# A change to a kernel

A Trainium2 kernel in Tile. Each change is traced through the code before it is run; then its result is given, and at the end why.

## The inputs

From the reference program:

~~~python
D_MODEL = 1024
BATCH = 1
SEQ = 256
DEPTH = 1
PLE_DIM = 256
MIX_WIDTH = D_MODEL
HG_WIDTH = D_MODEL // 2
HG_HEADS = 4
HG_DK = HG_WIDTH // HG_HEADS
HG_DV = HG_WIDTH // HG_HEADS
HG_CHUNK = 64
SB_WIDTH = MIX_WIDTH - HG_WIDTH
SB_HEADS = 8
SB_DH = SB_WIDTH // SB_HEADS
SB_BLOCK = 128
D_FF = -(-8 * D_MODEL // (3 * 256)) * 256
IN_COLS = 4 * HG_WIDTH + 3 * SB_WIDTH
EPS = 1e-6
D_MIX = D_MODEL
D_LRU = D_MIX // 2
LRU_HEADS = 8
LRU_HEAD_DIM = D_LRU // LRU_HEADS
CONV_WIDTH = 4
LRU_C = 8.0
D_GLA = D_MIX - D_LRU
GLA_HEADS = 4
GLA_DV = D_GLA // GLA_HEADS
GLA_DK = GLA_DV // 2
GLA_GATE_RANK = 16
GLA_GATE_NORM = 16.0
GLA_CHUNK = 64
N_GROUPS = 4
EXPERTS_PER_GROUP = 8
N_EXPERTS = N_GROUPS * EXPERTS_PER_GROUP
TOP_K = 2
D_EXPERT = D_MODEL // 2
MOE_BLOCK = 256
D_IN_PROJ = 2 * D_LRU + 2 * GLA_HEADS * GLA_DK + 2 * D_GLA + GLA_GATE_RANK
_drawn_inputs = setup_inputs
def setup_inputs(seed=0):
    out = dict(first_inputs(seed))
    for name, value in second_inputs(seed + 1).items():
        if name != "x":
            out[name + "_2"] = value
    return out
def setup_inputs(seed=0):
    import zlib
    import numpy as np
    out = dict(_drawn_inputs(seed))
    spreads = {}
    factors = {'conv_b_2': 3.393,
     'lru_br_2': 23.312,
     'lru_bi_2': 7.56,
     'gla_ba_2': 8.0,
     'b_coarse_2': 28.581,
     'b_fine_2': 8.0}
    for name, (base, spread) in spreads.items():
        noise = np.random.default_rng([zlib.crc32(name.encode()), seed]).standard_normal(out[name].shape)
        drawn = base * np.exp(spread * noise) if base else spread * noise
        out[name] = __import__('jax').numpy.asarray(drawn.astype(out[name].dtype))
    for name, factor in factors.items():
        out[name] = (out[name] * factor).astype(out[name].dtype)
    return out
~~~

## The kernel

This version passes the check below. Parts that the changes do not touch are left out, as marked.

~~~python
from contextlib import ExitStack
import concourse.bass as bass
import concourse.tile as tile
from concourse import mybir
from concourse._compat import with_exitstack
F32 = mybir.dt.float32
F32R = mybir.dt.float32r
BF16 = mybir.dt.bfloat16
I32 = mybir.dt.int32
AF = mybir.ActivationFunctionType
ALU = mybir.AluOpType
AX = mybir.AxisListType
PSUM = bass.MemoryType.PSUM
SP = mybir.EngineType.SP
P = 128
EPS = 1e-6
NEG = -1e30
N_EXP = 32
MAXPOS = 40
N_STATIC = 3
MIN_PAIRS = 5
@with_exitstack
def blocks_kernel(ctx: ExitStack, tc: tile.TileContext, d, out, dbg=None):
    nc = tc.nc
    dbg = dbg or (lambda name, ap: None)
    V, S, G, T = nc.vector, nc.scalar, nc.gpsimd, nc.tensor
    def pool(stack, name, bufs=1, **kw):
        return stack.enter_context(tc.tile_pool(name=name, bufs=bufs, reuse_waits="tile", **kw))
    const = pool(ctx, "const")
    res = pool(ctx, "res", 2)
    small = pool(ctx, "small", 4)
    ps = pool(ctx, "ps", 8, space=PSUM)
    dram = ctx.enter_context(tc.tile_pool(name="dram", bufs=1, space=bass.MemoryType.DRAM))
    mod_d = dram.tile([1, 6144], F32, name="mod_d")
    st1 = ctx.enter_context(ExitStack())
    big = pool(st1, "big", 2)
    rows = pool(st1, "rows", 3)
    uid = [0]
    def nm(s):
        uid[0] += 1
        return f"{s}_{uid[0]}"
    def pst():
        return ps.tile([P, 512], F32, tag="ps", name=nm("ps"))
    def fl(t):
        return t.rearrange("p a t -> p (a t)")
    def kview(w):
        return w.rearrange("(j p) c -> p j c", p=P)
    raw_p = pool(st1, "wraw", 4)
    spl_p = pool(st1, "wspl", 2)
# ... lines 50 to 55 left out
    HQ, HF, HI, HG, SQ, SK, SV = range(7)
    def plan_in(*which):
        for i, g in which:
            c0 = 512 * i + 256 * g
            plan.append((("in", i, g), w_in[:, :, c0:c0 + 256], [8, 256], True))
    def plan_mod(*chunks):
        for c in chunks:
            for k in range(2):
                plan.append((("mod", c, k), w_ada[:, 4 * k:4 * k + 4, 512 * c:512 * c + 512], [4, 512], False))
    def plan_cols(key, w, c0s):
        for c0 in c0s:
            plan.append(((key, c0), w[:, :, c0:c0 + 256], [8, 256], True))
    SLABS = ((SQ, 0), (SK, 0), (SQ, 1), (SK, 1), (SV, 0), (SV, 1), (HI, 0), (HI, 1), (HG, 0), (HG, 1))
# ... lines 69 to 73 left out
    MOD_B, MOD_C, MOD_D = (6, 7), (8, 9), (10, 11)
# ... lines 75 to 89 left out
    raws, parts = {}, {}
    def split(hi, lo, src, lo_eng=None):
        S.copy(hi, src)
        if lo_eng is None:
            lo_eng = V
        lo_eng.tensor_tensor(lo, src, hi.bitcast(F32), op=ALU.subtract)
    def advance(n_load, n_split):
        while st["loaded"] < min(n_load, len(plan)):
            key, src, shape, _ = plan[st["loaded"]]
            r = raw_p.tile([P] + shape, F32, tag="raw", name=nm("raw"))
            nc.sync.dma_start(r, src)
            raws[key] = r
            st["loaded"] += 1
        while st["split"] < min(n_split, len(plan)):
            key, src, shape, two = plan[st["split"]]
            if two:
                hi = spl_p.tile([P] + shape, F32R, tag="whi", name=nm("whi"))
                lo = spl_p.tile([P] + shape, F32R, tag="wlo", name=nm("wlo"))
                split(hi, lo, raws[key])
                parts[key] = (hi, lo)
            else:
                parts[key] = raws[key]
            st["split"] += 1
    def take(*key):
        assert plan[st["taken"]][0] == key, (plan[st["taken"]][0], key)
        st["taken"] += 1
        advance(st["taken"] + 4, st["taken"] + 1)
        return parts.pop(key)
    x0 = res.tile([P, 2, 1024], F32, tag="res", name="x0")
    xin = d["x"][0].rearrange("(a p) f -> p a f", p=P)
    for a in range(2):
        nc.sync.dma_start(x0[:, a, :], xin[:, a, :])
    def bcast_row(src, pl=None, eng=None, n=1024):
        t = (pl or rows).tile([P, n], F32, tag="row", name=nm("row"))
        (eng or nc.sync).dma_start(t, src.partition_broadcast(P))
        return t
    w_pre = bcast_row(d["attn_pre_norm"][0])
    advance(3, 0)
    ident = const.tile([P, P], F32, name="ident")
    ones = const.tile([P, P], F32, name="ones")
    G.memset(ones, 1.0)
    G.affine_select(out=ident, in_=ones, compare_op=ALU.is_equal, fill=0.0, base=0,
                    pattern=[[-1, P]], channel_multiplier=1)
    sel4 = big.tile([P, 8, 32], F32, name="sel4", bufs=1)
# ... lines 134 to 136 left out
    vec = const.tile([64, P], F32, name="vec")
    vcols = {}
    r0 = 0
    def vchunks(ap):
        return ap.rearrange("(a p) -> a p", p=P)
    vsrc = [
        ("gam", d["hg_lower_gamma"].rearrange("r (a p) -> (r a) p", p=P), 8),
# ... lines 144 to 151 left out
    for name, src, n in vsrc:
        nc.sync.dma_start(vec[r0:r0 + n, :], src)
        vcols[name] = (r0, n)
        r0 += n
    col = const.tile([P, 64], F32, name="col")
    def vcol(name, i=0, n=1):
        a = vcols[name][0] + i
        return col[:, a:a + n]
    def rsqrt_cols(ss, n, inv):
        m = small.tile([P, n], F32, tag=f"rm{n}", name=nm("rm"))
        V.tensor_scalar(m, ss, inv, EPS, op0=ALU.mult, op1=ALU.add)
        ti = small.tile([P, n], I32, tag=f"ri{n}", name=nm("ri"))
        V.tensor_scalar(ti, m.bitcast(I32), 1, None, op0=ALU.logical_shift_right)
        y = small.tile([P, n], F32, tag=f"ry{n}", name=nm("ry"))
        V.tensor_scalar(y.bitcast(I32), ti, -1.0, float(0x5F3759DF), op0=ALU.mult, op1=ALU.add)
        t = small.tile([P, n], F32, tag=f"rt{n}", name=nm("rt"))
        for _ in range(3):
            V.tensor_tensor(t, y, y, op=ALU.mult)
            V.tensor_tensor(t, t, m, op=ALU.mult)
            V.tensor_scalar(t, t, -0.5, 1.5, op0=ALU.mult, op1=ALU.add)
            V.tensor_tensor(y, y, t, op=ALU.mult)
        return y
    class SumSq:
        def __init__(self, c):
            self.c = c
            self.ss = small.tile([P, 2, c], F32, tag=f"ssq{c}", name=nm("ssq"))
        def add(self, a, i, src, junk):
            S.activation(junk, src, AF.Square, accum_out=self.ss[:, a, i:i + 1])
        def rsqrt(self, n):
            s2 = self.ss[:, :, 0]
            if self.c > 1:
                s2 = small.tile([P, 2], F32, tag="ss2", name=nm("ss2"))
                V.tensor_reduce(s2, self.ss, axis=AX.X, op=ALU.add)
            return rsqrt_cols(s2, 2, 1.0 / n)
    def transposed(src):
        hi = big.tile([P, 8, 256], F32R, tag="uTh", name=nm("uTh"), bufs=1)
        lo = big.tile([P, 8, 256], F32R, tag="uTl", name=nm("uTl"), bufs=1)
        for j in range(0, 8, 2):
            pt = pst()
            for k in range(2):
                for a in range(2):
                    T.transpose(pt[:, k * 256 + a * P:k * 256 + (a + 1) * P],
                                src[:, a, (j + k) * P:(j + k + 1) * P], ident)
            h = fl(hi[:, j:j + 2, :])
            S.copy(h, pt)
            V.tensor_tensor(fl(lo[:, j:j + 2, :]), pt, h.bitcast(F32), op=ALU.subtract)
        return hi, lo
    def scaled(u, src, rs):
        V.tensor_scalar(u[:, 0, :], src[:, 0, :], rs[:, 0:1], None, op0=ALU.mult)
        S.activation(u[:, 1, :], src[:, 1, :], AF.Copy, scale=rs[:, 1:2])
    def mm3(o, l, r, start, stop):
        T.matmul(o, l[0], r[0], start=start, stop=False)
        T.matmul(o, l[0], r[1], start=False, stop=False)
        T.matmul(o, l[1], r[0], start=False, stop=stop)
    def fm_half(o, w, u, m):
        for j in range(8):
            mm3(o[:, m * 256:(m + 1) * 256],
                (w[0][:, j, m * P:(m + 1) * P], w[1][:, j, m * P:(m + 1) * P]),
                (u[0][:, j, :], u[1][:, j, :]), j == 0, j == 7)
    def fm_pair(o, w, u):
        for m in range(2):
            fm_half(o, w, u, m)
    def tm_half(o, w, u, a, js=range(8)):
        js = list(js)
        for j in js:
            mm3(o[:, a * 256:(a + 1) * 256],
                (u[0][:, j, a * P:(a + 1) * P], u[1][:, j, a * P:(a + 1) * P]),
                (w[0][:, j, :], w[1][:, j, :]), j == js[0], j == js[-1])
    def tm_pair(o, w, u, js=range(8)):
        for a in range(2):
            tm_half(o, w, u, a, js)
    def drain(g):
        for _ in g:
            pass
    def weave(main, fill, every=1, count=1):
        for i, _ in enumerate(main):
            if i % every == every - 1:
                for _ in range(count):
                    next(fill, None)
    ssx = SumSq(1)
    with tc.tile_pool(name="n0", bufs=1, reuse_waits="tile") as n0:
        u = n0.tile([P, 2, 1024], F32, name="u0")
        xw = n0.tile([P, 2, 1024], F32, name="xw0")
        for a in range(2):
            ssx.add(a, 0, x0[:, a, :], u[:, a, :])
            V.tensor_tensor(xw[:, a, :], x0[:, a, :], w_pre, op=ALU.mult)
        scaled(u, xw, ssx.rsqrt(1024))
        uT = transposed(u)
    o_stack = ExitStack()
    op_ = pool(o_stack, "op")
    oT_hi = op_.tile([P, 8, 256], F32R, name="oT_hi")
    oT_lo = op_.tile([P, 8, 256], F32R, name="oT_lo")
    mix_stack = ExitStack()
    mp = pool(mix_stack, "mix")
    mp2 = pool(mix_stack, "mix2", 2)
    it_t = mp.tile([P, P], I32, name="it_t")
    G.iota(it_t, [[1, P]], base=0, channel_multiplier=0)
    it_s = mp.tile([P, P], I32, name="it_s")
    G.iota(it_s, [[0, P]], base=0, channel_multiplier=1)
    xor = mp.tile([P, P], I32, name="xor")
    V.tensor_tensor(xor, it_t, it_s, op=ALU.bitwise_xor)
# ... lines 253 to 256 left out
    while h < P:
        lmask[h] = mp.tile([P, P], I32, name=f"lm{h}")
        V.tensor_scalar(lmask[h], xor, float(h), None, op0=ALU.is_ge)
        h *= 2
    identb = mp.tile([P, P], BF16, name="identb")
    V.tensor_copy(identb, ident)
    negm = mp.tile([P, P], BF16, name="negm")
    G.memset(negm, 0.0)
    G.affine_select(out=negm, in_=negm, compare_op=ALU.is_gt, fill=NEG, base=0,
                    pattern=[[-1, P]], channel_multiplier=1)
    rst_sb = mp.tile([P, 386], F32, name="rst_sb")
# ... lines 268 to 270 left out
    Gs2 = [mp.tile([P, 3, 129], F32, name=f"Gs{r}") for r in range(2)]
# ... lines 272 to 274 left out
    f = [mp.tile([P, 2, 256], F32, name=f"f{g}") for g in range(2)]
    KR = [mp.tile([P, 2, 256], F32, name=f"KR{g}") for g in range(2)]
    QD = [mp.tile([P, 2, 256], F32, name=f"QD{g}") for g in range(2)]
    q0 = [mp.tile([P, 2, 256], F32, name=f"q0{g}") for g in range(2)]
    for g in range(2):
        pf = pst()
        fm_pair(pf, take("in", HF, g), uT)
        if g == 0:
            vps = pst()
            T.transpose(vps[:, :64], vec, ident[:64, :64])
            V.tensor_copy(col, vps[:, :64])
            gm = mp.tile([P, 12], F32, name="gm")
# ... lines 287 to 290 left out
            lb = mp.tile([P, 8], F32, name="lb")
# ... lines 292 to 295 left out
            c32 = const.tile([P, 8, 32], F32, name="c32")
            cs = small.tile([P, 8], F32, tag="cs", name="cs", bufs=1)
# ... lines 298 to 301 left out
        S.activation(fl(KR[g]), pf, AF.Sigmoid, scale=-1.0)
        for m in range(2):
            hh = 2 * g + m
            V.tensor_scalar(f[g][:, m, :], f[g][:, m, :], lb[:, 4 + hh:5 + hh], lb[:, hh:hh + 1],
                            op0=ALU.mult, op1=ALU.add)
            V.tensor_scalar(KR[g][:, m, :], KR[g][:, m, :], lb[:, 4 + hh:5 + hh], None, op0=ALU.mult)
        pq = pst()
        fm_pair(pq, take("in", HQ, g), uT)
        sq = mp2.tile([P, 512], F32, tag="sq", name=nm("sq"))
        S.activation(sq, pq, AF.Sigmoid)
        V.tensor_tensor(fl(q0[g]), sq, pq, op=ALU.mult)
        V.tensor_tensor(fl(QD[g]), fl(q0[g]), fl(f[g]), op=ALU.mult)
    sqT = mp.tile([P, 4, 256], F32, name="sqT")
    skT = mp.tile([P, 4, 256], F32, name="skT")
    sv = mp.tile([P, 2, 512], F32, name="sv")
    vi = mp.tile([P, 2, 512], F32, name="vi")
    sg = mp.tile([P, 4, 256], F32, name="sg")
    Sd = [mp.tile([P, 4, P], F32, name=f"Sd{g}") for g in range(2)]
    So = mp.tile([P, 4, P], F32, name="So")
    def slabs():
        for g in range(2):
            for dst, i in ((sqT, SQ), (skT, SK)):
                pp = pst()
                w = take("in", i, g)
                for m in range(2):
                    fm_half(pp, w, uT, m)
                    yield
                S.copy(fl(dst[:, 2 * g:2 * g + 2, :]), pp)
        mods = modulation(range(6))
        for dst, i in ((sv, SV), (vi, HI)):
            for g in range(2):
                pp = pst()
                w = take("in", i, g)
                for a in range(2):
                    tm_half(pp, w, uT, a)
                    yield
                S.copy(dst[:, :, 256 * g:256 * g + 256], pp.rearrange("p (a c) -> p a c", a=2))
                next(mods)
                yield
                next(mods)
        for g in range(2):
# ... lines 343 to 347 left out
            sq = mp2.tile([P, 512], F32, tag="sq", name=nm("sq"))
# ... lines 349 to 356 left out
    def hgrn_levels():
        for g in range(2):
# ... lines 359 to 364 left out
            V.tensor_tensor(Sd[g], pp.rearrange("p (b t) -> p b t", b=4),
                            ident.unsqueeze(1).to_broadcast([P, 4, P]), op=ALU.mult)
            yield
        TOT = [fl(f[0]), fl(f[1])]
        for lev in range(7):
            h = 1 << lev
            nb = 512 // (2 * h)
            for g in range(2):
# ... lines 373 to 390 left out
                if h < 64:
                    nt = mp.tile([P, nb], F32, name=nm("tot"), tag=f"tot{h}_{g}")
# ... lines 393 to 396 left out
        for hh in range(4):
            g, m = divmod(hh, 2)
            T.matmul(pp[:, hh * P:(hh + 1) * P], KR[g][:, m, 0:P], QD[g][:, m, P:2 * P],
                     start=True, stop=True)
        S.copy(fl(So), pp)
        yield
    ssq = small.tile([P, 2, 2, 2], F32, tag="ssqm", name="ssqm", bufs=1)
    def sq_cols(which, g, src):
        sq = mp2.tile([P, 512], F32, tag="sq", name=nm("sq"))
        S.activation(sq, src, AF.Square)
        pc = pst()
        for a in range(2):
            for m in range(2):
                T.matmul(pc[:, 2 * a:2 * a + 2], sq[:, m * 256 + a * P:m * 256 + (a + 1) * P],
                         ones[:, 0:2], start=m == 0, stop=m == 1)
        V.tensor_copy(ssq[:, which, :, g], pc[:, :4].rearrange("p (a c) -> p a c", c=2)[:, :, 0])
    def hgrn_out():
        for g in range(2):
# ... lines 415 to 422 left out
            og = mp2.tile([P, 512], F32, tag="sq", name=nm("og"))
# ... lines 424 to 429 left out
    def sb_scores():
        for hp in range(4):
# ... lines 432 to 441 left out
            for r in range(2):
                z = zs[r][:, :384]
                be = mp2.tile([P, 384], F32, tag="be", name=nm("be"))
# ... lines 445 to 447 left out
                E = mp2.tile([P, 3, 129], F32, tag="E", name=nm("E"), bufs=1)
# ... lines 449 to 454 left out
            for r in range(2):
# ... lines 456 to 458 left out
                at = mp2.tile([P, 384], F32, tag="AT", name=nm("AT"))
# ... lines 460 to 486 left out
    MG = ((0, 4), (4, 12))
    mps = {}
    def modulation(chunks):
        for c in chunks:
# ... lines 491 to 500 left out
            part = big.tile([P, 512], F32, tag="part", name=nm("part"), bufs=1)
# ... lines 502 to 504 left out
            if c == hi_c - 1:
# ... lines 506 to 508 left out
                mrow = big.tile([8, 512], F32, tag="mrow", name=nm("mrow"), bufs=1)
                gmat = big.tile([8, 512], F32, tag="gmat", name=nm("gmat"), bufs=1)
# ... lines 511 to 513 left out
                one = small.tile([8, 1], F32, tag="one", name=nm("one"))
# ... lines 515 to 518 left out
            yield
    def mod_row(n, pl=None):
        i = mod_names.index(n)
        return bcast_row(mod_d[0, 1024 * i:1024 * i + 1024], pl)
    def chain(*gs):
        for g in gs:
            yield from g
    def both(main, tail):
        for s in main:
            next(tail, None)
            yield s
        for s in tail:
            yield s
# ... lines 532 to 536 left out
    s4 = small.tile([P, 4], F32, tag="s4", name="s4", bufs=1)
# ... lines 538 to 546 left out
    mixt = mop.tile([P, 2, 1024], F32, name="mixt")
    ssm = SumSq(4)
    for cb in range(4):
# ... lines 550 to 553 left out
        cs_ = slice(256 * cb, 256 * cb + 256)
        for a in range(2):
# ... lines 556 to 559 left out
            junk = mop2.tile([P, 256], F32, tag="jk", name=nm("jk"))
# ... lines 561 to 566 left out
    rs = ssm.rsqrt(1024)
    h1 = res.tile([P, 2, 1024], F32, tag="res", name="h1")
    ssh = SumSq(1)
    hw = mop.tile([P, 2, 1024], F32, name="hw")
# ... lines 571 to 585 left out
    hid_hi = fp.tile([P, 22, 256], F32R, name="hid_hi")
    hid_lo = fp.tile([P, 22, 256], F32R, name="hid_lo")
    def gate_up(i):
        pg = pst()
        fm_pair(pg, take("gu", 256 * i), uT)
        pu = pst()
        fm_pair(pu, take("gu", 2816 + 256 * i), uT)
        sl = fp2.tile([P, 512], F32, tag="sl", name=nm("sl"))
        S.activation(sl, pg, AF.Silu)
        V.tensor_tensor(sl, sl, pu, op=ALU.mult)
        split(fl(hid_hi[:, 2 * i:2 * i + 2, :]), fl(hid_lo[:, 2 * i:2 * i + 2, :]), sl)
    for i in range(3):
        gate_up(i)
    bd = [c2.tile([P, 4, P], F32, name=f"bd{i}") for i in range(2)]
# ... lines 600 to 604 left out
    wa2 = c2.tile([16, 256], F32, name="wa2")
    nc.sync.dma_start(wa2, d["gla_wa2_2"][0])
    gn_row = c2.tile([P, P], F32, name="gn_row")
    nc.sync.dma_start(gn_row, d["gla_gnorm_2"][0].partition_broadcast(P))
    wl = c2.tile([P, 8, 16], F32, name="wl")
    nc.sync.dma_start(wl, w_in2[:, :, 2560:2576])
    wlh = c2.tile([P, 8, 16], F32R, name="wlh")
    wll = c2.tile([P, 8, 16], F32R, name="wll")
    split(wlh, wll, wl, V)
    rst_gl = c2.tile([P, 512], F32, name="rst_gl")
    G.memset(rst_gl, 1.0)
    G.memset(rst_gl.rearrange("p (c i) -> p c i", i=64)[:, :, 0:1], 0.0)
    gmask = c2.tile([P, P], I32, name="gmask")
# ... lines 618 to 621 left out
    lm = c2.tile([P, 12], F32, name="lm")
# ... lines 623 to 630 left out
    wr = const.tile([P, 8, 36], F32, name="wr")
    nc.sync.dma_start(wr[:, :, 0:4], kview(d["w_coarse_2"][0]))
    nc.sync.dma_start(wr[:, :, 4:36], kview(d["w_fine_2"][0]))
    br = const.tile([1, 36], F32, name="br")
    nc.sync.dma_start(br[:, 0:4], d["b_coarse_2"])
    nc.sync.dma_start(br[:, 4:36], d["b_fine_2"])
    sut = const.tile([P, P], F32, name="sut")
    G.affine_select(out=sut, in_=ones, compare_op=ALU.is_gt, fill=0.0, base=0,
                    pattern=[[1, P]], channel_multiplier=-1)
    iot = const.tile([P, P], F32, name="iot")
    G.iota(iot, [[1, P]], base=0, channel_multiplier=0, allow_small_or_imprecise_dtypes=True)
    desc = const.tile([P, 36], F32, name="desc")
    G.iota(desc[:, 0:32], [[-1, 32]], base=32, channel_multiplier=0, allow_small_or_imprecise_dtypes=True)
    G.iota(desc[:, 32:36], [[-1, 4]], base=4, channel_multiplier=0, allow_small_or_imprecise_dtypes=True)
    qx = const.tile([P, 4], F32, name="qx")
# ... lines 646 to 650 left out
    evm = const.tile([P, P], F32, name="evm")
    V.tensor_copy(evm, qx[:, 1:2].to_broadcast([P, P]))
    NP = MAXPOS // 2
    off = const.tile([P, NP], F32, name="off")
# ... lines 655 to 658 left out
    p_sb = fp.tile([P, 2, 256], F32, name="p_sb")
# ... lines 660 to 671 left out
    for a in range(2):
        for n in range(2):
            junk = fp2.tile([P, 512], F32, tag="sl", name=nm("jk"))
            ssy.add(a, n, acc[a][n], junk)
    pT = [fp.tile([P, 2, 256], F32R, name=f"pT{i}") for i in range(2)]
    pt = pst()
# ... lines 678 to 681 left out
    V.tensor_tensor(fl(pT[1]), pt, fl(pT[0]).bitcast(F32), op=ALU.subtract)
    rs = ssy.rsqrt(1024)
    h2 = res.tile([P, 2, 1024], F32, tag="res", name="h2")
# ... lines 685 to 694 left out
    pps = pp1.tile([P, 2, 1024], F32, name="pps")
    for a in range(2):
        for n in range(2):
            po = pst()
            for k in range(2):
                mm3(po, (pT[0][:, k, a * P:(a + 1) * P], pT[1][:, k, a * P:(a + 1) * P]),
                    (wpp[0][:, k, 512 * n:512 * n + 512], wpp[1][:, k, 512 * n:512 * n + 512]),
                    k == 0, k == 1)
            S.copy(pps[:, a, 512 * n:512 * n + 512], po)
    drain(modulation(MOD_C))
    hT = transposed(h2)
    ffn.close()
    dbg("h2", h2)
    x2 = res.tile([P, 2, 1024], F32, tag="res", name="x2")
    xA = pp1.tile([P, 2, 1024], F32, name="xA")
    rowA, rowB = mod_row("A1"), mod_row("B1")
    ss2 = SumSq(4)
    for cb in range(4):
        w = take("pg", 256 * cb)
        po = pst()
        tm_pair(po, w, hT)
        sgm = pp2.tile([P, 2, 256], F32, tag="sgm", name=nm("sgm"))
        S.activation(fl(sgm), po, AF.Sigmoid)
        cs_ = slice(256 * cb, 256 * cb + 256)
        V.tensor_tensor(sgm, sgm, pps[:, :, cs_], op=ALU.mult)
        V.tensor_tensor(x2[:, :, cs_], sgm, h2[:, :, cs_], op=ALU.add)
        for a in range(2):
            ss2.add(a, cb, x2[:, a, cs_], sgm[:, a, :])
        G.tensor_tensor(xA[:, :, cs_], x2[:, :, cs_], rowA[:, cs_].unsqueeze(1).to_broadcast([P, 2, 256]),
                        op=ALU.mult)
    dbg("x2", x2)
    modD = modulation(MOD_D)
    next(modD)
    rs = ss2.rsqrt(1024)
    for a in range(2):
        V.scalar_tensor_tensor(xA[:, a, :], xA[:, a, :], rs[:, a:a + 1], rowB, op0=ALU.mult, op1=ALU.add)
    drain(modD)
    dbg("hin", xA)
    uT = transposed(xA)
    ple.close()
    W, wsrc = [], [d["w_gate_2"][0], d["w_up_2"][0], d["w_down_2"][0]]
    mo = ExitStack()
    def load_expert(i, e, k):
        j = wsrc[k].shape[1] // P
        nc.sync.dma_start(W[3 * (i % 3) + k], wsrc[k][e].rearrange("o (p j) f -> p (o j f)", j=j))
    def open_w(n):
        wp = pool(mo, nm("mw"), side="right")
        for i in range(len(W), len(W) + n):
            W.append(wp.tile([P, 4096], F32, name=f"mw{i}"))
            if i < 3 * N_STATIC:
                load_expert(i // 3, slice(i // 3, i // 3 + 1), i % 3)
    mts = ExitStack()
    mtp = pool(mts, "mt")
    mT_hi = mtp.tile([P, 8, 256], F32R, name="mT_hi")
    mT_lo = mtp.tile([P, 8, 256], F32R, name="mT_lo")
    rowG1, rowA2, rowB2 = mod_row("G1"), mod_row("A2"), mod_row("B2")
    lru = ExitStack()
    lp = pool(lru, "lru")
    gla = ExitStack()
    gp = pool(gla, "gla")
    pl = pst()
    for a in range(2):
        for j in range(8):
            mm3(pl[:, 16 * a:16 * a + 16], (uT[0][:, j, a * P:(a + 1) * P], uT[1][:, j, a * P:(a + 1) * P]),
                (wlh[:, j, :], wll[:, j, :]), j == 0, j == 7)
    glt = gp.tile([P, 32], F32, name="glt")
    V.tensor_copy(glt, pl[:, :32])
    pl = pst()
    for a in range(2):
        T.transpose(pl[0:16, a * P:(a + 1) * P], glt[:, 16 * a:16 * a + 16], ident)
    glr = gp.tile([16, 256], F32, name="glr")
    V.tensor_copy(glr, pl[0:16, :256])
    pk = pst()
    fm_pair(pk, take("in2", 1280), uT)
# ... lines 769 to 771 left out
    la = gp.tile([P, 2, 256], F32, name="la")
    mn = gp.tile([P, 2, 256], F32, name="mn")
# ... lines 774 to 777 left out
    S.activation(fl(la), fl(la), AF.Exp, scale=-1.0)
    S.activation(fl(la), fl(la), AF.Ln, bias=1.0)
    V.tensor_tensor(fl(mn), fl(mn), fl(la), op=ALU.subtract)
    bcum = la
    V.tensor_tensor_scan(fl(bcum), rst_gl, fl(mn), 0.0, op0=ALU.mult, op1=ALU.add)
    eb = gp.tile([P, 2, 256], F32, name="eb")
    enb = gp.tile([P, 2, 256], F32, name="enb")
    ebl = gp.tile([P, 2, 256], F32, name="ebl")
# ... lines 786 to 788 left out
    S.activation(fl(eb), fl(bcum), AF.Exp, scale=1.0 / 16)
    S.activation(fl(enb), fl(bcum), AF.Exp, scale=-1.0 / 16)
    S.activation(fl(ebl), fl(ebl), AF.Exp, scale=1.0 / 16)
    eb4 = fl(eb).rearrange("p (c i) -> p c i", i=64)
    kneg, kdec = enb, ebl
    V.tensor_tensor(fl(kneg), pk, fl(enb), op=ALU.mult)
    V.tensor_tensor(fl(kdec), pk, fl(ebl), op=ALU.mult)
# ... lines 796 to 799 left out
    xp = lp.tile([P, 4, 260], F32, name="xp")
    G.memset(xp[:, :, 0:3], 0.0)
    xc = lp.tile([P, 4, 256], F32, name="xc")
    for g in range(2):
        px = pst()
        fm_pair(px, take("in2", 256 * g), uT)
        S.copy(xp[:, 2 * g:2 * g + 2, 3:259], px.rearrange("p (a t) -> p a t", a=2))
        for i in (2 * g, 2 * g + 1):
            V.tensor_scalar(xc[:, i, :], xp[:, i, 0:256], vcol("cw", i), vcol("cb", i),
# ... lines 809 to 812 left out
    vg = gp.tile([P, 2, 512], F32, name="vg")
    sgo = gp.tile([P, 2, 512], F32, name="sgo")
    gy = [lp.tile([P, 512], F32, name=f"gy{g}") for g in range(2)]
    def slabs2():
        for g in range(2):
            pv = pst()
            w = take("in2", 1536 + 256 * g)
            for a in range(2):
                tm_half(pv, w, uT, a)
                yield
            S.copy(vg[:, :, 256 * g:256 * g + 256], pv.rearrange("p (a c) -> p a c", a=2))
        for g in range(2):
            pgo = pst()
# ... lines 826 to 842 left out
    Sg = gp.tile([P, 2, 4, P], F32, name="Sg")
    G.memset(Sg, 0.0)
    stt_ = [gp.tile([P, 2, 256], F32, name=f"st{c}") for c in range(3)]
    for t in stt_:
        G.memset(t, 0.0)
    rg = lp.tile([P, 4, 256], F32, name="rg")
    ig = lp.tile([P, 4, 256], F32, name="ig")
    av = lp.tile([P, 4, 256], F32, name="av")
    tv_ = lp.tile([P, 4, 256], F32, name="tv_")
    ss8 = small.tile([P, 8], F32, tag="ss8", name="ss8", bufs=1)
    og_ps = []
    def gla_scores(a):
        pse = [pst(), pst()]
        for hp in range(2):
            for r in range(2):
                T.matmul(pse[r][:, hp * P:(hp + 1) * P], kneg[64 * r:64 * r + 64, hp, a * P:(a + 1) * P],
                         qd[64 * r:64 * r + 64, hp, a * P:(a + 1) * P], start=True, stop=True)
        for r in range(2):
            V.copy_predicated(Sg[:, a].rearrange("p (hp r) t -> p hp r t", r=2)[:, :, r, :],
                              gmask.unsqueeze(1).to_broadcast([P, 2, P]),
                              pse[r][:, :256].rearrange("p (hp t) -> p hp t", hp=2))
    def lru_gate(w, dst, bn):
        for g in range(2):
            pr = pst()
            for m in range(2):
                i = 2 * g + m
                T.matmul(pr[:, m * 256:(m + 1) * 256], w[:, i, :], xc[:, i, :], start=True, stop=True)
                S.activation(dst[:, i, :], pr[:, m * 256:(m + 1) * 256], AF.Sigmoid, bias=vcol(bn, i))
    def mixers2():
        yield
        pt = pst()
        for a in range(2):
            for hp in range(2):
                T.transpose(pt[:, (2 * a + hp) * P:(2 * a + hp + 1) * P], kdec[:, hp, a * P:(a + 1) * P], ident)
        S.copy(fl(bcum), pt)
        gla_scores(0)
        yield
# ... lines 880 to 888 left out
        for c in range(3):
# ... lines 890 to 897 left out
            for r in range(2):
                rr, cr = slice(64 * r, 64 * r + 64), slice(r * P, (r + 1) * P)
                if c == 0:
                    S.copy(t[rr, :, cr], pk3[rr, :, cr])
                    continue
                for hp in range(2):
# ... lines 904 to 907 left out
        V.scalar_tensor_tensor(fl(tv_), fl(rg), 1.0, fl(tv_), op0=ALU.add, op1=ALU.mult)
        V.tensor_scalar(fl(tv_), fl(tv_), 1e-34, None, op0=ALU.max)
        S.activation(fl(tv_), fl(tv_), AF.Sqrt)
        yield
        for a in range(2):
            po = pst()
            for hh in range(4):
                hp, r = divmod(hh, 2)
                T.matmul(po[:, hh * P:(hh + 1) * P], Sg[:, a, hh, :], vg[:, a, hh * P:(hh + 1) * P],
                         start=True, stop=False, skip_group_check=True)
                for cc in range(2):
                    c = 2 * a + cc
                    if c > 0:
                        T.matmul(po[64 * cc:64 * cc + 64, hh * P:(hh + 1) * P],
                                 qd[:, hp, c * 64:c * 64 + 64], stt_[c - 1][:, hp, r * P:(r + 1) * P],
                                 start=False, stop=True, skip_group_check=True)
            for hh in range(4):
                junk = gp.tile([P, P], F32, tag="junk", name=nm("junk"))
                S.activation(junk, po[:, hh * P:(hh + 1) * P], AF.Square,
                             accum_out=ss8[:, 4 * a + hh:4 * a + hh + 1])
            og_ps.append(po)
            yield
        G.tensor_tensor(fl(tv_), fl(tv_), fl(ig), op=ALU.mult)
        G.memset(av[:, :, 0:1], 0.0)
        V.tensor_tensor_scan(fl(ig), fl(av), fl(tv_), 0.0, op0=ALU.mult, op1=ALU.add)
# ... lines 933 to 935 left out
    weave(mixers2(), fill2)
    rs8 = rsqrt_cols(ss8, 8, 1.0 / 128)
    drain(fill2)
    for a in range(2):
        for hh in range(4):
            c_ = slice(hh * P, (hh + 1) * P)
            V.scalar_tensor_tensor(sgo[:, a, c_], og_ps[a][:, c_], rs8[:, 4 * a + hh:4 * a + hh + 1],
                                   sgo[:, a, c_], op0=ALU.mult, op1=ALU.mult)
    dbg("gl", sgo)
    dbg("lru_h", ig)
    for j in range(0, 4, 2):
        pt = pst()
        for k in range(2):
            for a in range(2):
                T.transpose(pt[:, k * 256 + a * P:k * 256 + (a + 1) * P],
                            sgo[:, a, (j + k) * P:(j + k + 1) * P], ident)
        hi_ = fl(mT_hi[:, 4 + j:6 + j, :])
        S.copy(hi_, pt)
        V.tensor_tensor(fl(mT_lo[:, 4 + j:6 + j, :]), pt, hi_.bitcast(F32), op=ALU.subtract)
    for g in range(2):
        V.tensor_tensor(gy[g], gy[g], fl(ig[:, 2 * g:2 * g + 2, :]), op=ALU.mult)
        split(fl(mT_hi[:, 2 * g:2 * g + 2, :]), fl(mT_lo[:, 2 * g:2 * g + 2, :]), gy[g], G if g else V)
    gla.close()
    lru.close()
    advance(len(plan), 0)
    open_w(3)
    xs = ExitStack()
    xsp = pool(xs, "xs")
    xsp2 = pool(xs, "xs2", 2)
    x3 = res.tile([P, 2, 1024], F32, tag="res", name="x3")
    xA = xsp.tile([P, 2, 1024], F32, name="xA2")
    ss3 = SumSq(4)
    for cb in range(4):
        w = take("out2", 256 * cb)
        po = pst()
        tm_pair(po, w, (mT_hi, mT_lo))
        cs_ = slice(256 * cb, 256 * cb + 256)
        V.tensor_tensor(x3[:, :, cs_], po.rearrange("p (a c) -> p a c", a=2),
                        rowG1[:, cs_].unsqueeze(1).to_broadcast([P, 2, 256]), op=ALU.mult)
        V.tensor_tensor(x3[:, :, cs_], x3[:, :, cs_], x2[:, :, cs_], op=ALU.add)
        for a in range(2):
            junk = xsp2.tile([P, 256], F32, tag="jk", name=nm("jk"))
            ss3.add(a, cb, x3[:, a, cs_], junk)
        G.tensor_tensor(xA[:, :, cs_], x3[:, :, cs_], rowA2[:, cs_].unsqueeze(1).to_broadcast([P, 2, 256]),
                        op=ALU.mult)
    dbg("x3", x3)
    rs = ss3.rsqrt(1024)
    h2m = res.tile([P, 2, 1024], F32, tag="res", name="h2m")
    for a in range(2):
        V.scalar_tensor_tensor(h2m[:, a, :], xA[:, a, :], rs[:, a:a + 1], rowB2, op0=ALU.mult, op1=ALU.add)
    dbg("h2m", h2m)
    xs.close()
    mts.close()
    st1.close()
    open_w(9 - len(W))
    mp = pool(mo, "moe")
    hhi = mp.tile([P, 2, 8, P], F32R, name="hhi")
    hlo = mp.tile([P, 2, 8, P], F32R, name="hlo")
    rk = ExitStack()
    rp = pool(rk, "router")
    h2T = rp.tile([P, 8, 256], F32, name="h2T")
    for j in range(0, 8, 2):
        pt = pst()
        for k in range(2):
            for a in range(2):
                T.transpose(pt[:, k * 256 + a * P:k * 256 + (a + 1) * P],
                            h2m[:, a, (j + k) * P:(j + k + 1) * P], ident)
        S.copy(fl(h2T[:, j:j + 2, :]), pt)
    for a in range(2):
        hv = h2m[:, a, :].rearrange("t (p j) -> t j p", j=8)
        S.copy(hhi[:, a], hv)
        V.tensor_tensor(hlo[:, a], hv, hhi[:, a].bitcast(F32), op=ALU.subtract)
    pl = pst()
    for a in range(2):
        o = pl[:, 36 * a:36 * a + 36]
        for j in range(8):
            T.matmul(o, h2T[:, j, a * P:(a + 1) * P], wr[:, j, :], start=j == 0, stop=False)
        T.matmul(o, ones[0:1, :], br, start=False, stop=True)
    L = rp.tile([P, 2, 36], F32, name="L")
    V.tensor_copy(L.rearrange("p a c -> p (a c)"), pl[:, 0:72])
    dbg("L", L)
    def bc(t, n):
        return t.unsqueeze(2).to_broadcast([P, 2, n])
    def first_max(src, n, dcol, name):
        m = rp.tile([P, 2], F32, name=name + "m")
        V.tensor_reduce(m, src, axis=AX.X, op=ALU.max)
        oh = rp.tile([P, 2, n], F32, name=name + "oh")
        V.tensor_tensor(oh, src, bc(m, n), op=ALU.is_equal)
        V.tensor_tensor(oh, oh, desc[:, dcol:dcol + n].unsqueeze(1).to_broadcast([P, 2, n]), op=ALU.mult)
        k = rp.tile([P, 2], F32, name=name + "k")
        V.tensor_reduce(k, oh, axis=AX.X, op=ALU.max)
        V.tensor_tensor(oh, oh, bc(k, n), op=ALU.is_equal)
        return m, oh
    cl = L[:, :, 0:4]
    cm, cg = first_max(cl, 4, 32, "c")
    ce = rp.tile([P, 2, 4], F32, name="ce")
    V.tensor_tensor(ce, cl, bc(cm, 4), op=ALU.subtract)
    S.activation(ce, ce, AF.Exp)
    pg_ = rp.tile([P, 2], F32, name="pg_")
    V.tensor_reduce(pg_, ce, axis=AX.X, op=ALU.add)
    V.tensor_scalar(cg, cg, -1.0, -NEG, op0=ALU.add, op1=ALU.mult)
    fm = rp.tile([P, 2, 32], F32, name="fm")
# ... lines 1038 to 1042 left out
    fm2 = rp.tile([P, 2, 32], F32, name="fm2")
    V.scalar_tensor_tensor(fm2, O1, 3 * NEG, fm, op0=ALU.mult, op1=ALU.add)
    m2, O2 = first_max(fm2, 32, 0, "f2")
    wt = mp.tile([P, 2, 2], F32, name="wt")
    e2 = rp.tile([P, 2], F32, name="e2")
    V.tensor_tensor(e2, m2, m1, op=ALU.subtract)
    S.activation(e2, e2, AF.Exp)
    dn = rp.tile([P, 2], F32, name="dn")
    V.scalar_tensor_tensor(dn, e2, 1.0, pg_, op0=ALU.add, op1=ALU.mult)
    V.reciprocal(wt[:, :, 0], dn)
    V.tensor_tensor(wt[:, :, 1], wt[:, :, 0], e2, op=ALU.mult)
    M = rp.tile([P, 2, 32], F32, name="M")
    V.tensor_tensor(M, O1, O2, op=ALU.add)
# ... lines 1056 to 1059 left out
    M4 = rp.tile([P, 2, 4, 32], F32, name="M4")
# ... lines 1061 to 1065 left out
    act = rp.tile([P, 2], F32, name="act")
    V.tensor_tensor(act, pc[:, 0:2], qx[:, 0:1].to_broadcast([P, 2]), op=ALU.is_gt)
    actb = rp.tile([P, P], F32, name="actb")
# ... lines 1069 to 1073 left out
    prow = rp.tile([P, P + 4], F32, name="prow")
    V.tensor_copy(prow, pp_[:, 0:P + 4])
    oh = rp.tile([P, MAXPOS], F32, name="oh")
    V.tensor_scalar(oh, iot[:, 0:MAXPOS], prow[:, P + 2:P + 3], act[:, 0:1], op0=ALU.is_equal, op1=ALU.mult)
    pe = pst()
    T.matmul(pe[:, 0:MAXPOS], evm, oh, start=True, stop=True)
    ei = mp.tile([1, MAXPOS + 1], I32, name="ei")
    V.tensor_copy(ei[:, 0:MAXPOS], pe[0:1, 0:MAXPOS])
    V.tensor_copy(ei[:, MAXPOS:MAXPOS + 1], prow[0:1, P:P + 1])
    dbg("ei", ei)
    Q = rp.tile([P, 4, 32], F32, name="Q")
    for r in range(4):
        V.tensor_scalar(Q[:, r, :], prow[:, 32 * r:32 * r + 32], -1.0 * r, 64.0, op0=ALU.add, op1=ALU.mult)
    Qd = rp.tile([P, 3, 32], F32, name="Qd")
    V.tensor_tensor(Qd, Q[:, 1:4, :], Q[:, 0:3, :], op=ALU.subtract)
    rank = rp.tile([P, 2, 32], F32, name="rank")
    V.tensor_copy(rank.rearrange("p a e -> p (a e)"), pr_[:, 0:64])
    D = rp.tile([P, 2, 32], F32, name="D")
    V.tensor_tensor(D, rank, Q[:, 0:1, :].to_broadcast([P, 2, 32]), op=ALU.add)
    tmp = rp.tile([P, 2, 32], F32, name="tmp")
# ... lines 1094 to 1097 left out
        V.tensor_tensor(D, D, tmp, op=ALU.add)
    dst = rp.tile([P, 2, 2], F32, name="dst")
    for k, O in enumerate((O1, O2)):
        V.tensor_tensor(tmp, O, D, op=ALU.mult)
        V.tensor_reduce(dst[:, :, k], tmp, axis=AX.X, op=ALU.add)
    dbg("dst", dst)
    dbg("wt", wt)
    dsh = mp.tile([P, 4, NP], F32, name="dsh")
    for i in range(4):
        V.tensor_scalar(dsh[:, i, :], off, -1.0, dst[:, i // 2, i % 2:i % 2 + 1], op0=ALU.mult, op1=ALU.add)
    rk.close()
    npos = nc.values_load(ei[0:1, MAXPOS:MAXPOS + 1], min_val=N_STATIC, max_val=MAXPOS)
    y = res.tile([P, 2, 1024], F32, tag="res", name="y")
    mq = pool(mo, "moe2", 2)
    def pair(pr):
        new = [i for i in (2 * pr, 2 * pr + 1) if i >= N_STATIC]
        es = [nc.values_load(ei[0:1, i:i + 1], engines=[SP], min_val=0, max_val=N_EXP - 1) for i in new]
        for k in range(3):
            for i, e in zip(new, es):
                load_expert(i, bass.ds(e, 1), k)
        wg, wu, wd = ([W[3 * ((2 * pr + r) % 3) + k] for r in range(2)] for k in range(3))
        Gw = mq.tile([P, 2, P], F32, tag="Gw", name=nm("Gw"))
        Gu = mq.tile([P, 2, P], F32R, tag="Gu", name=nm("Gu"))
        g1 = mq.tile([P, P], F32, tag="g1", name=nm("g1"), bufs=1)
        for a in range(2):
            V.tensor_scalar(Gw[:, a], iot, dsh[:, 2 * a, pr:pr + 1], wt[:, a, 0:1],
                            op0=ALU.is_equal, op1=ALU.mult)
            V.tensor_scalar(g1, iot, dsh[:, 2 * a + 1, pr:pr + 1], wt[:, a, 1:2],
                            op0=ALU.is_equal, op1=ALU.mult)
            V.tensor_tensor(Gw[:, a], Gw[:, a], g1, op=ALU.add)
            V.tensor_scalar(Gu[:, a], Gw[:, a], 0.0, None, op0=ALU.is_gt)
        xg = mq.tile([P, 8, P], F32, tag="xg", name=nm("xg"), bufs=1)
        for jh in range(2):
            px = pst()
            for jj in range(4):
                j = 4 * jh + jj
                o = px[:, jj * P:(jj + 1) * P]
                for a in range(2):
                    T.matmul(o, hhi[:, a, j, :], Gu[:, a], start=a == 0, stop=False)
                    T.matmul(o, hlo[:, a, j, :], Gu[:, a], start=False, stop=a == 1)
            S.copy(xg[:, 4 * jh:4 * jh + 4, :].rearrange("p j s -> p (j s)"), px)
        GT = mq.tile([P, 256], F32, tag="GT", name=nm("GT"))
        pt = pst()
        for a in range(2):
            T.transpose(pt[:, a * P:(a + 1) * P], Gw[:, a], ident)
        V.tensor_copy(GT, pt[:, :256])
        ph = []
        for w in (wg, wu):
            po = pst()
            for j in range(8):
                for r in range(2):
                    T.matmul(po[64 * r:64 * r + 64, :], xg[:, j, 64 * r:64 * r + 64],
                             w[r][:, 512 * j:512 * j + 512], start=j == 0, stop=j == 7)
            ph.append(po)
        hd = mq.tile([P, 512], F32, tag="hd", name=nm("hd"), bufs=1)
        S.activation(hd, ph[0], AF.Silu)
        V.tensor_tensor(hd, hd, ph[1], op=ALU.mult)
        hT_ = mq.tile([P, 4, P], F32, tag="hT_", name=nm("hT_"), bufs=1)
        pt = pst()
        hv = hd.rearrange("s (p j) -> s j p", j=4)
        for j in range(4):
            T.transpose(pt[:, j * P:(j + 1) * P], hv[:, j, :], ident)
        S.copy(hT_.rearrange("p j s -> p (j s)"), pt)
        Y = mq.tile([P, 1024], F32, tag="Y", name=nm("Y"), bufs=1)
        for n in range(2):
            po = pst()
            for j in range(4):
                for r in range(2):
                    T.matmul(po[64 * r:64 * r + 64, :], hT_[:, j, 64 * r:64 * r + 64],
                             wd[r][:, 1024 * j + 512 * n:1024 * j + 512 * n + 512],
                             start=j == 0, stop=j == 3)
            S.copy(Y[:, 512 * n:512 * n + 512], po)
        for a in range(2):
            for n in range(2):
                po = pst()
                T.matmul(po, GT[:, a * P:(a + 1) * P], Y[:, 512 * n:512 * n + 512], start=True, stop=True)
                dst_ = y[:, a, 512 * n:512 * n + 512]
                if pr == 0:
                    V.tensor_copy(dst_, po)
                else:
                    V.tensor_tensor(dst_, dst_, po, op=ALU.add)
    for pr in range(MIN_PAIRS):
        pair(pr)
    with ExitStack() as ifs:
        for pr in range(MIN_PAIRS, NP):
            ifs.enter_context(tc.If(npos > 2 * pr))
            pair(pr)
    dbg("y", y)
    rowG2 = mq.tile([P, 1024], F32, tag="xg", name="rowG2", bufs=1)
    nc.sync.dma_start(rowG2, mod_d[0, 5120:6144].partition_broadcast(P))
    ssf = SumSq(1)
    for a in range(2):
        V.tensor_tensor(y[:, a], y[:, a], rowG2, op=ALU.mult)
        V.tensor_tensor(y[:, a], y[:, a], x3[:, a], op=ALU.add)
        junk = mq.tile([P, 1024], F32, tag="xg", name=nm("jk"), bufs=1)
        ssf.add(a, 0, y[:, a], junk)
    rowF = mq.tile([P, 1024], F32, tag="Y", name="rowF", bufs=1)
    nc.sync.dma_start(rowF, d["g_final_2"].partition_broadcast(P))
    rs = ssf.rsqrt(1024)
    for a in range(2):
        V.scalar_tensor_tensor(y[:, a], y[:, a], rs[:, a:a + 1], rowF, op0=ALU.mult, op1=ALU.mult)
        nc.sync.dma_start(out[0].rearrange("(a p) f -> p a f", p=P)[:, a, :], y[:, a])
    mo.close()
_INS = [
    "x", "p", "attn_pre_norm", "w_in", "hg_lower_gamma", "hg_out_norm", "sb_out_norm", "w_out",
    "attn_post_norm", "ffn_pre_norm", "w_gate_up", "w_down", "ffn_post_norm", "ple_proj",
    "ple_gate", "c_2", "w_ada_2", "b_ada_2", "g_mix_2", "g_ffn_2", "g_final_2", "w_in_2",
    "conv_w_2", "conv_b_2", "lru_wr_2", "lru_br_2", "lru_wi_2", "lru_bi_2", "lru_lambda_2",
    "gla_wa2_2", "gla_ba_2", "gla_gnorm_2", "w_out_2", "w_coarse_2", "b_coarse_2", "w_fine_2",
    "b_fine_2", "w_gate_2", "w_up_2", "w_down_2",
]
def kernel(**inputs):
    import numpy as _np
    import concourse.bacc as _bacc
    from concourse.bass_utils import run_bass_kernel_spmd as _run
    nc = _bacc.Bacc("TRN2", target_bir_lowering=False, num_devices=1)
    arrays, args = {}, {}
    for name in _INS:
        a = _np.ascontiguousarray(inputs[name])
        arrays[f"in_{name}_dram"] = a
        args[name] = nc.dram_tensor(f"in_{name}_dram", a.shape, mybir.dt.from_np(a.dtype),
                                    kind="ExternalInput").ap()
    out = nc.dram_tensor("out_0_dram", (1, 256, 1024), F32, kind="ExternalOutput").ap()
    with tile.TileContext(nc) as tc:
        blocks_kernel(tc, args, out)
    r = _run(nc, [arrays], core_ids=[0])
    return r.results[0]["out_0_dram"]
~~~

## The check

Each version is built for the chip and then run in the instruction-level simulator with its race detector on. The run must end, and the outputs must be finite and agree with the reference within bounds. A version can fail by a data race, a semaphore race, a deadlock, NaN or inf, wrong values, a read of memory that it has not written, or a refusal by the build. The simulator fills memory that was never written with NaN and refuses most reads of bytes that still belong to an earlier tile. Tile gives a tile its slot at its first write; tiles of one tag take their slots in the order in which the code first writes them, while other ready work may be reordered; a deadlock over slots is found when the kernel is built.

## Change 1, to the kernel above

~~~diff
--- before.py
+++ after.py
@@ -120,7 +120,7 @@
     for a in range(2):
         nc.sync.dma_start(x0[:, a, :], xin[:, a, :])
     def bcast_row(src, pl=None, eng=None, n=1024):
-        t = (pl or rows).tile([P, n], F32, tag="row", name=nm("row"))
+        t = (pl or rows).tile([P, n], F32, tag="row" if pl is None else nm("rowt"), name=nm("row"))
         (eng or nc.sync).dma_start(t, src.partition_broadcast(P))
         return t
     w_pre = bcast_row(d["attn_pre_norm"][0])
@@ -991,6 +991,7 @@
     mp = pool(mo, "moe")
     hhi = mp.tile([P, 2, 8, P], F32R, name="hhi")
     hlo = mp.tile([P, 2, 8, P], F32R, name="hlo")
+    rowG2 = mod_row("G2", mp)
     rk = ExitStack()
     rp = pool(rk, "router")
     h2T = rp.tile([P, 8, 256], F32, name="h2T")
@@ -1107,17 +1108,20 @@
         V.tensor_scalar(dsh[:, i, :], off, -1.0, dst[:, i // 2, i % 2:i % 2 + 1], op0=ALU.mult, op1=ALU.add)
     rk.close()
     npos = nc.values_load(ei[0:1, MAXPOS:MAXPOS + 1], min_val=N_STATIC, max_val=MAXPOS)
-    y = res.tile([P, 2, 1024], F32, tag="res", name="y")
     mq = pool(mo, "moe2", 2)
-    def pair(pr):
-        new = [i for i in (2 * pr, 2 * pr + 1) if i >= N_STATIC]
-        es = [nc.values_load(ei[0:1, i:i + 1], engines=[SP], min_val=0, max_val=N_EXP - 1) for i in new]
+    yr = res.tile([P, 2, 1024], F32, tag="res", name="yr")
+    Y, rowF = yr[:, 0], yr[:, 1]
+    nc.sync.dma_start(rowF, d["g_final_2"].partition_broadcast(P))
+    def load_pos(i):
+        e = nc.values_load(ei[0:1, i:i + 1], engines=[SP], min_val=0, max_val=N_EXP - 1)
         for k in range(3):
-            for i, e in zip(new, es):
-                load_expert(i, bass.ds(e, 1), k)
-        wg, wu, wd = ([W[3 * ((2 * pr + r) % 3) + k] for r in range(2)] for k in range(3))
-        Gw = mq.tile([P, 2, P], F32, tag="Gw", name=nm("Gw"))
-        Gu = mq.tile([P, 2, P], F32R, tag="Gu", name=nm("Gu"))
+            load_expert(i, bass.ds(e, 1), k)
+    GT = mq.tile([P, 256], F32, name="GT", bufs=1)
+    xg = mq.tile([P, 8, P], F32, name="xg", bufs=1)
+    Gws = [mq.tile([P, 2, P], F32, name=f"Gw{i}", bufs=1) for i in range(2)]
+    def one_hots(pr):
+        Gw = Gws[pr % 2]
+        Gu = mq.tile([P, 2, P], F32R, tag="Gu", name=nm("Gu"), bufs=1)
         g1 = mq.tile([P, P], F32, tag="g1", name=nm("g1"), bufs=1)
         for a in range(2):
             V.tensor_scalar(Gw[:, a], iot, dsh[:, 2 * a, pr:pr + 1], wt[:, a, 0:1],
@@ -1126,7 +1130,8 @@
                             op0=ALU.is_equal, op1=ALU.mult)
             V.tensor_tensor(Gw[:, a], Gw[:, a], g1, op=ALU.add)
             V.tensor_scalar(Gu[:, a], Gw[:, a], 0.0, None, op0=ALU.is_gt)
-        xg = mq.tile([P, 8, P], F32, tag="xg", name=nm("xg"), bufs=1)
+        return Gu
+    def gather(Gu):
         for jh in range(2):
             px = pst()
             for jj in range(4):
@@ -1136,11 +1141,15 @@
                     T.matmul(o, hhi[:, a, j, :], Gu[:, a], start=a == 0, stop=False)
                     T.matmul(o, hlo[:, a, j, :], Gu[:, a], start=False, stop=a == 1)
             S.copy(xg[:, 4 * jh:4 * jh + 4, :].rearrange("p j s -> p (j s)"), px)
-        GT = mq.tile([P, 256], F32, tag="GT", name=nm("GT"))
-        pt = pst()
+    def scatter():
         for a in range(2):
-            T.transpose(pt[:, a * P:(a + 1) * P], Gw[:, a], ident)
-        V.tensor_copy(GT, pt[:, :256])
+            for n in range(2):
+                po = pst()
+                T.matmul(po, GT[:, a * P:(a + 1) * P], Y[:, 512 * n:512 * n + 512], start=True, stop=True)
+                dst_ = x3[:, a, 512 * n:512 * n + 512]
+                V.tensor_tensor(dst_, dst_, po, op=ALU.add)
+    def pair(pr):
+        wg, wu, wd = ([W[3 * ((2 * pr + r) % 3) + k] for r in range(2)] for k in range(3))
         ph = []
         for w in (wg, wu):
             po = pst()
@@ -1149,16 +1158,25 @@
                     T.matmul(po[64 * r:64 * r + 64, :], xg[:, j, 64 * r:64 * r + 64],
                              w[r][:, 512 * j:512 * j + 512], start=j == 0, stop=j == 7)
             ph.append(po)
+        Gu = one_hots(pr + 1) if pr + 1 < NP else None
         hd = mq.tile([P, 512], F32, tag="hd", name=nm("hd"), bufs=1)
         S.activation(hd, ph[0], AF.Silu)
         V.tensor_tensor(hd, hd, ph[1], op=ALU.mult)
+        if pr:
+            scatter()
+        pt = pst()
+        Gw = Gws[pr % 2]
+        for a in range(2):
+            T.transpose(pt[:, a * P:(a + 1) * P], Gw[:, a], ident)
+        S.copy(GT, pt[:, :256])
         hT_ = mq.tile([P, 4, P], F32, tag="hT_", name=nm("hT_"), bufs=1)
         pt = pst()
         hv = hd.rearrange("s (p j) -> s j p", j=4)
         for j in range(4):
             T.transpose(pt[:, j * P:(j + 1) * P], hv[:, j, :], ident)
         S.copy(hT_.rearrange("p j s -> p (j s)"), pt)
-        Y = mq.tile([P, 1024], F32, tag="Y", name=nm("Y"), bufs=1)
+        if Gu is not None:
+            gather(Gu)
         for n in range(2):
             po = pst()
             for j in range(4):
@@ -1166,37 +1184,29 @@
                     T.matmul(po[64 * r:64 * r + 64, :], hT_[:, j, 64 * r:64 * r + 64],
                              wd[r][:, 1024 * j + 512 * n:1024 * j + 512 * n + 512],
                              start=j == 0, stop=j == 3)
-            S.copy(Y[:, 512 * n:512 * n + 512], po)
-        for a in range(2):
-            for n in range(2):
-                po = pst()
-                T.matmul(po, GT[:, a * P:(a + 1) * P], Y[:, 512 * n:512 * n + 512], start=True, stop=True)
-                dst_ = y[:, a, 512 * n:512 * n + 512]
-                if pr == 0:
-                    V.tensor_copy(dst_, po)
-                else:
-                    V.tensor_tensor(dst_, dst_, po, op=ALU.add)
+            cs_ = slice(512 * n, 512 * n + 512)
+            V.tensor_tensor(Y[:, cs_], po, rowG2[:, cs_], op=ALU.mult)
+        with ExitStack() as es:
+            for i in (2 * pr + 3, 2 * pr + 4):
+                if i < MAXPOS:
+                    if i >= 2 * MIN_PAIRS:
+                        es.enter_context(tc.If(npos > i))
+                    load_pos(i)
+    gather(one_hots(0))
     for pr in range(MIN_PAIRS):
         pair(pr)
     with ExitStack() as ifs:
         for pr in range(MIN_PAIRS, NP):
             ifs.enter_context(tc.If(npos > 2 * pr))
             pair(pr)
-    dbg("y", y)
-    rowG2 = mq.tile([P, 1024], F32, tag="xg", name="rowG2", bufs=1)
-    nc.sync.dma_start(rowG2, mod_d[0, 5120:6144].partition_broadcast(P))
-    ssf = SumSq(1)
-    for a in range(2):
-        V.tensor_tensor(y[:, a], y[:, a], rowG2, op=ALU.mult)
-        V.tensor_tensor(y[:, a], y[:, a], x3[:, a], op=ALU.add)
-        junk = mq.tile([P, 1024], F32, tag="xg", name=nm("jk"), bufs=1)
-        ssf.add(a, 0, y[:, a], junk)
-    rowF = mq.tile([P, 1024], F32, tag="Y", name="rowF", bufs=1)
-    nc.sync.dma_start(rowF, d["g_final_2"].partition_broadcast(P))
-    rs = ssf.rsqrt(1024)
-    for a in range(2):
-        V.scalar_tensor_tensor(y[:, a], y[:, a], rs[:, a:a + 1], rowF, op0=ALU.mult, op1=ALU.mult)
-        nc.sync.dma_start(out[0].rearrange("(a p) f -> p a f", p=P)[:, a, :], y[:, a])
+    scatter()
+    dbg("y", x3)
+    for a in range(2):
+        ssf = small.tile([P, 1], F32, tag="ssf", name=nm("ssf"))
+        S.activation(xg.rearrange("p j s -> p (j s)"), x3[:, a], AF.Square, accum_out=ssf)
+        rs = rsqrt_cols(ssf, 1, 1.0 / 1024)
+        V.scalar_tensor_tensor(x3[:, a], x3[:, a], rs, rowF, op0=ALU.mult, op1=ALU.mult)
+        nc.sync.dma_start(out[0].rearrange("(a p) f -> p a f", p=P)[:, a, :], x3[:, a])
     mo.close()
 _INS = [
     "x", "p", "attn_pre_norm", "w_in", "hg_lower_gamma", "hg_out_norm", "sb_out_norm", "w_out",
~~~

### Trace

1. Hunks in order.
   - `bcast_row`: tag is `"row"` without `pl`, otherwise a fresh `rowt` tag.
   - `rowG2 = mod_row("G2", mp)` is moved into pool `moe`.
   - `y` is replaced by `yr`, tag `res`, holding `Y` and `rowF`.
   - `load_pos` replaces the loads at the head of a pair.
   - `GT`, `xg` and `Gws[0..1]` become single persistent tiles.
   - `one_hots`, `gather` and `scatter` are split out, and `scatter` adds into `x3`.
   - `pair` is pipelined: one-hots and gather for pr+1, scatter for pr-1, loads at the end under `tc.If(npos > i)`.
   - The tail uses `ssf`, `rsqrt_cols(ssf, 1, ...)`, and `xg` as junk.

2. Is `rowG2` the same data? The old source was `mod_d[0, 5120:6144]`; the new one is `1024 * i` with `i = mod_names.index("G2")`, so i must be 5. The definition of `mod_names` is left out. Six 1024-wide rows fill `[1, 6144]`, and `MOD_D` (chunks 10 and 11 of 512) covers row 5. `drain(modD)` is traced before this read. The writes to `mod_d` are in left-out lines, and Tile tracks the DRAM tile. Nothing printed contradicts index 5.

3. Can the tag change break a call with `pl`? Each such row now has its own slot rather than a shared one. That removes waits and can only add bytes. Other calls with `pl` may lie in left-out lines, so the growth of those pools cannot be formed. In `moe` there is one call: 4096 B.

4. Space in the MoE phase.
   - Old `moe2`: Gw 2048, Gu 2048, g1 512, xg 4096, GT 2048, hd 2048, hT_ 2048, Y 4096 = 18944 B.
   - New `moe2`: GT 1024, xg 4096, Gw0 and Gw1 2048, Gu 1024, g1 512, hd 2048, hT_ 2048 = 12800 B. With `rowG2` that is 16896 B, less than before.
   - While `router` is open, `moe2` is not. Printed router tiles are h2T 8192, M4 1024, prow 528, actb 512, Q 512, Qd 384, L 288, rank/D/tmp 768, fm/fm2/M 768, two 256 B one-hots, oh 160, and small ones near 200, about 13.8 KB. Adding 4096 gives about 17.9 KB, under the old 18944 B.
   - `small` gains ssf, rm1, ri1, ry1 and rt1 at four slots each: 80 B of data, 640 B at 32 B per slot. The MoE phase stays within its old peak. The totals of earlier phases cannot be formed.

5. Slots of tag `res`, two of them: x3 and h2m are live before `yr`. The first write of `yr` is the DMA of `rowF`, so it needs the slot of h2m, whose last readers are the router transposes and the hhi/hlo splits. These are all earlier in the code and do not depend on `yr`. x3 stays live, as it did with `y`. There is no cycle. `Y` and `rowF` are disjoint halves of 4096 B.

6. Weight slots, `W[3*(i%3)+k]`. `open_w` loads positions 0, 1, 2.
   - Pair 0 reads slots 0, 1, then loads 3 (slot 0) and 4 (slot 1).
   - Pair 1 reads positions 2 (slot 2) and 3 (slot 0), then loads 5 (slot 2) and 6 (slot 0).
   - Pair 2 reads 4 and 5.
   - In general 2pr+3 and 2pr+4 match 2pr and 2pr+1 mod 3, the two slots the pair has just read. The loads are traced after the `wd` matmuls, so Tile has read-before-write edges.

7. The conditional loads: is a needed position ever skipped? Pair 3 loads 9 always and 10 under `npos > 10`. Pair 4 loads 11 under `npos > 11`, and 12 nested under `npos > 12`. Pair 5 runs when `npos > 10`. With npos = 11, position 11 is not loaded and slot 2 keeps position 8's finite weights; position 11 is unused. Its 64 rows have no matching destinations if ranks stay below npos, so Gw and Gu are zero there and so is xg. Silu(0) times 0 gives 0, with no NaN. With npos = 13, pair 6 reads 12 and 13; 12 came from pair 4, whose nesting holds since 13 > 11. At pair 18, 39 is loaded and 40 is rejected by `i < MAXPOS`. Pair 19 loads nothing.

8. Do nested blocks match? The inner `ExitStack` closes before `pair` returns, then the outer one enters the next `npos > 2 * pr`. `npos` is loaded without an engine restriction, and `e` is loaded and used inside the same block by SP. Unexecuted DMAs in an If are Tile's to account for; the earlier pairs also put DMAs inside Ifs.

9. Pipeline by hand.
   - Before pair 0: `one_hots(0)` writes Gws[0], and `gather` writes xg.
   - Pair 0: ph reads xg; `one_hots(1)` writes Gws[1]; no scatter; GT comes from Gws[0]; `gather` overwrites xg after both ph matmul groups; Y is written in full, two 512-column halves.
   - Pair 1: ph reads xg(1); `one_hots(2)` writes Gws[0], whose transposes preceded it; `scatter` uses GT(0) and Y(0); then GT(1), xg(2), Y(1).
   - Pair 4: prepares pair 5 whether or not it runs, and `dsh` column 5 exists.
   - Pair 19: `pr + 1 < NP` fails, Gu is None, and `gather` is skipped.

   The final `scatter()` after the Ifs finds the GT and Y of the last pair that ran, whichever it was. Each pair is therefore added exactly once.

10. Gu has one slot. Its new first write in pair pr follows the last read of the old Gu, in the gather of pair pr-1. Later work does not hold the old one, so there is no slot cycle. Gu is written and consumed in the same block.

11. PSUM: `pst` has eight one-bank slots. In a pair ph holds two until hd; four scatter tiles, two transposes, two gather tiles and two Y tiles follow, each with one reader after it. No reader of a tile waits on a tile allocated eight later. Bank sharing between engines is within one tile, where Tile orders same-bank accesses. The accumulation groups keep their start/stop flags.

12. Operand rules. `V.tensor_tensor(Y[:, cs_], po, rowG2[:, cs_])` has one PSUM input, as does the add into x3; the Trainium skill's page on PSUM allows a VectorE instruction at most one tensor input from PSUM. `S.copy(GT, ...)` reads fp32 PSUM. No GpSimd operand in PSUM and no DMA on PSUM is added.

13. Arithmetic: the old result was (sum of GT^T Y) * G2 + x3. G2 varies by column only, so scaling Y's columns first is equal up to rounding. x3 is fully written by the cb loop, and its readers for h2m are through `ss3` and xA.

14. Tail: `xg` as junk is 1024 columns and waits for its matmul readers. `ssf` is `[P, 1]`, and `rs` is `[P, 1]` from the same routine. For each a, the square is taken before the in-place normalisation of that half. `rowF` has not been overwritten, since Y uses only half 0. Mean scale 1/1024 and EPS are unchanged.

15. Weighing: no fault follows from the printed lines. The riskiest new access is the conditional early load into slots that the pair has just read; it closes by `for i in (2 * pr + 3, 2 * pr + 4)` standing after the `wd` matmuls. What remains is the unseen `mod_names`, any unseen `pl` callers, and space in earlier phases. The forecast is a pass.

Verdict before the run: it passes the check (chance of passing: 77 in 100).

### Result

The version passed the check.

## Why change 1 passed

A near version deadlocked:

~~~text
DeadlockException: Deadlock detected!
Tile Gw_681_6494 (needed by I-6459, BassTileConditionalBlock from kernel.py::1198) is waiting for a slot of tag 'Gw' of pool 'moe2' (bufs=2); all of that tag's slots are held by Gw_647_6182, Gw_664_6338.
If the tiles on a line above must be live at the same time, raise bufs= for their tag or give some of them another tag.
  line 1231, in kernel: with tile.TileContext(nc) as tc:
~~~

From that version to this one:

~~~diff
--- before.py
+++ after.py
@@ -1119,7 +1119,7 @@
     GT = mq.tile([P, 256], F32, name="GT", bufs=1)
     xg = mq.tile([P, 8, P], F32, name="xg", bufs=1)
-    Gws = {}
+    Gws = [mq.tile([P, 2, P], F32, name=f"Gw{i}", bufs=1) for i in range(2)]
     def one_hots(pr):
-        Gw = Gws[pr] = mq.tile([P, 2, P], F32, tag="Gw", name=nm("Gw"))
+        Gw = Gws[pr % 2]
         Gu = mq.tile([P, 2, P], F32R, tag="Gu", name=nm("Gu"), bufs=1)
         g1 = mq.tile([P, P], F32, tag="g1", name=nm("g1"), bufs=1)
@@ -1166,5 +1166,5 @@
             scatter()
         pt = pst()
-        Gw = Gws.pop(pr)
+        Gw = Gws[pr % 2]
         for a in range(2):
             T.transpose(pt[:, a * P:(a + 1) * P], Gw[:, a], ident)
~~~

The easiest place to break was the lifetime of `Gw`. `one_hots(pr + 1)` writes it in one pair, and the next pair's transposes read it, one `tc.If` deeper once `pr + 1` reaches `MIN_PAIRS`. `Gws = [... bufs=1) for i in range(2)]` makes two persistent tiles. `gather(one_hots(0))` first writes `Gws[0]`, and pair 0 first writes `Gws[1]`, both outside every `tc.If`. No conditional block therefore has to obtain a Gw slot. `Gws[pr % 2]` alternates them: pair `pr` fills the other tile before its transposes read its own.

The near version made a new tile of tag 'Gw' in each `one_hots`, with bufs=2. Its message says that `Gw_681_6494`, needed by the conditional block I-6459, waits while `Gw_647_6182` and `Gw_664_6338` hold both slots. The names are 17 apart, which matches the 17 `nm` calls of a middle pair, so they belong to three consecutive pairs. By data flow two slots would do. Likely the holders' releases fell outside the nested block, which is scheduled as one unit and could not start without the third slot; the message does not name the release. That a tile takes its slot at first write comes from the stated check; the exhausted tag comes from the message.

On a chip. No chip run of this version is shown, and a pass in the simulator leaves that open.

The trace in hindsight. Step 9 decided the data side: it follows the first writes of `Gws[0]` and `Gws[1]` and the reuse of `Gws[0]`, and finds each pair added once. It asks nothing about slots across the Ifs. Step 10 asks that only of Gu, and step 15 ranks the early weight loads as riskiest, so the real hazard was never named. The recounts hold: 18944, 12800 and 16896 B, and positions 9 to 12 in pairs 3 and 4. The pass settles the doubts about `mod_names`, any unseen `pl` callers and earlier space for this build and simulator run. Steps 2 and 3 rested partly on left-out lines, and step 7's unused-row argument rested on left-out rank lines. Which npos values were exercised is not shown; the npos = 11 and 13 cases are not run as far as printed.

To carry over. When software pipelining carries a tile from one pair into the next across nested `tc.If` blocks, check where each tile is first written and released, not just how many are live; tiles first written before the blocks need no new slot inside them.
